# A change to a kernel

A Trainium2 kernel in raw Bass. Each change is traced through the code before it is run; then its result is given, and at the end why.

## The inputs

From the reference program:

~~~python
D_MODEL = 1024
BATCH = 1
SEQ = 256
DEPTH = 2
GRID_W = 64
CTX_LEN = 256
N_MIXERS = 4
Q_BLOCK = 128
ROPE_BASE = 10000.0
EPS = 1e-6
ADA_CHUNKS = 6
RET_HEADS = 4
RET_DK = D_MODEL // RET_HEADS
RET_DV = 2 * RET_DK
RET_CHUNK = 128
DIFF_HEADS = 8
DIFF_DH = D_MODEL // (2 * DIFF_HEADS)
DIFF_DV = 2 * DIFF_DH
NA_HEADS = 16
NA_DH = D_MODEL // NA_HEADS
NA_WIN_H = 8
NA_WIN_W = 16
MLA_HEADS = 16
MLA_Q_RANK = 256
MLA_KV_RANK = 128
MLA_NOPE = 64
MLA_ROPE = 32
MLA_V = 64
MLA_QK = MLA_NOPE + MLA_ROPE
FFN_HIDDEN = -(-8 * D_MODEL // (3 * 256)) * 256
N_MIXERS_2 = 2
D_FF = 4 * D_MODEL
CONV_WIDTH = 31
CONV_DIM = D_MODEL
MLSTM_INNER = 2 * D_MODEL
MLSTM_HEADS = 4
MLSTM_HEAD_DIM = MLSTM_INNER // MLSTM_HEADS
QKV_CONV_WIDTH = 5
CHUNK = 128
N_A = (DEPTH + 1) // 2
N_B = DEPTH // 2
ALPHA = (2 * DEPTH) ** 0.25
BETA = (8 * DEPTH) ** -0.25
LN_EPS = 1e-5
_drawn_inputs = setup_inputs
def setup_inputs(seed=0):
    out = dict(first_inputs(seed))
    for name, value in second_inputs(seed + 1).items():
        if name != "x":
            out[name + "_2"] = value
    return out
def setup_inputs(seed=0):
    import zlib
    import numpy as np
    out = dict(_drawn_inputs(seed))
    spreads = {}
    factors = {'ret_norm_g': 8.0,
     'diff_q_norm_g': 8.0,
     'diff_k_norm_g': 8.0,
     'diff_lambda': 8.0,
     'diff_subln_g': 24.052,
     'ada_b_2': 2.995,
     'conv_b_pw1_2': 8.0,
     'conv_b_dw_2': 8.0,
     'conv_ln_g_2': 35.719,
     'conv_ln_b_2': 41.824,
     'conv_b_pw2_2': 22.635,
     'ml_b_conv_2': 8.0,
     'ml_b_o_2': 26.115,
     'ml_gn_g_2': 28.546,
     'ml_skip_2': 28.586}
    for name, (base, spread) in spreads.items():
        noise = np.random.default_rng([zlib.crc32(name.encode()), seed]).standard_normal(out[name].shape)
        drawn = base * np.exp(spread * noise) if base else spread * noise
        out[name] = __import__('jax').numpy.asarray(drawn.astype(out[name].dtype))
    for name, factor in factors.items():
        out[name] = (out[name] * factor).astype(out[name].dtype)
    return out
~~~

## The kernel

This version passes the check below. Parts that the changes do not touch are left out, as marked.

~~~python
import math
from contextlib import ExitStack
import numpy as np
import concourse.bass as bass
from concourse import mybir
P = 128
D = 1024
LAT = 256
CTX = 256
TOK = LAT + CTX
DC = D // P
GRID_W = 64
# ... lines 13 to 37 left out
PHASES = [("ret_qk", 16), ("ret_v", 16), ("ret_g", 16), ("ret_out", 16), ("ffn0_in", 44), ("ffn0_out", 22),
          ("diff_q", 8), ("diff_k", 8), ("diff_v", 8), ("diff_out", 8), ("ffn1_in", 44), ("ffn1_out", 22),
          ("pw1", 16), ("pw2", 8),
# ... lines 41 to 43 left out
FIRST = {}
_n = 0
for _name, _count in PHASES:
    FIRST[_name] = _n
# ... lines 48 to 52 left out
BANK_PHASES = [("ret_v", 4, 4), ("ret_out", 1, 8), ("ffn0_out", 1, 8), ("diff_out", 1, 8),
               ("ffn1_out", 1, 8), ("pw2", 1, 8), ("mlp0a_out", 1, 8), ("mlp0b_out", 1, 8), ("ml_v", 4, 4),
# ... lines 55 to 67 left out
SLOTS = 4
# ... lines 69 to 152 left out
def program(nc, weights, ada, c_rows_d, x_t, ctx2_t, vecs_d, consts_d, ret_rope_d, ret_decay_d, diff_tab_d, lam_d,
# ... lines 154 to 159 left out
    MUL, ADD, SUB, MAX, MIN = ALU.mult, ALU.add, ALU.subtract, ALU.max, ALU.min
    ctx = ExitStack()
    with ctx:
# ... lines 163 to 166 left out
        RAW = at("w_raw", [P, SLOTS, 1024], 0)
        WHI = at("w_hi", [P, SLOTS, 1024], 16 * K, F32R)
        WLO = at("w_lo", [P, SLOTS, 1024], 32 * K, F32R)
# ... lines 170 to 239 left out
                eng.wait_ge(S("tile_done"), FIRST[ph] + tile0 + DC // per)
# ... lines 241 to 324 left out
        def S(name):
            held = SHARED[name][0] if name in SHARED else name
            if held not in sems:
                sems[held] = ctx.enter_context(nc.semaphore(held))
            return sems[held]
# ... lines 330 to 373 left out
                eng.wait_ge(S("tile_done"), FIRST[ph] + COUNT[ph] // groups * (group + 1))
# ... lines 375 to 389 left out
        def _(sp):
# ... lines 391 to 396 left out
            for n in range(ADA_FIRST):
                if n == 4:
                    for s in range(LOOKAHEAD):
                        sp.dma_start(RAW[:, s, :], weights[s]).then_inc(raw_full[s], 16)
                sp.dma_start(ADA_RAW[:, n, :], ada[n]).then_inc(S(f"ada_first{n // 2}"), 16)
            sp.dma_start(RAW[:, LOOKAHEAD, :], weights[LOOKAHEAD]).then_inc(raw_full[LOOKAHEAD], 16)
# ... lines 403 to 416 left out
            def load_early_ada(ph, n_ada, g0, area, ahead=None):
                n0 = FIRST[ph] + SLOTS + LOOKAHEAD
                for t in range(COUNT[ph]):
# ... lines 420 to 422 left out
                    sp.wait_ge(S("w_lo_done"), t + (n0 + 1 - SLOTS))
                    sp.dma_start(RAW[:, slot, :], weights[t + n0]).then_inc(raw_full[slot], 16)
# ... lines 425 to 428 left out
            def conv_shifts(p, blocks=range(4)):
                slot = p % CONV_RING
                sp.wait_ge(S("pw1_a_free"), p + 1)
                if p >= CONV_RING:
                    sp.wait_ge(S("conv_pe_done"), p - CONV_RING + 1)
                for i in blocks:
                    sp.dma_start(CSHIFT[:, slot, i, :], conv_shifted_rows(p, i)).then_inc(S(f"conv_shifted{slot}"), 16)
            def load_phase(ph, n_ada=0, g0=0, area=None, goes_on=False, at_tile=0):
                n0 = FIRST[ph] + SLOTS + LOOKAHEAD + at_tile
                total = COUNT[ph] - at_tile - (SLOTS + LOOKAHEAD if ph == PHASES[-1][0] else 0)
                if ph == "ffn0_in" and not at_tile:
                    total = n_ada
                paired = n_ada if goes_on or not n_ada else n_ada - 4
                def step(t, s, with_ada):
                    slot = (n0 + s) % SLOTS
                    sp.wait_ge(S("w_lo_done"), t + (n0 + 1 - SLOTS))
                    sp.dma_start(RAW[:, slot, :], weights[t + n0]).then_inc(raw_full[slot], 16)
                    if with_ada:
                        sp.wait_ge(S("ada_used"), t + (g0 + 1))
                        load_ada(t + (g0 + 2), s % 2, area)
                tiles(sp, paired, 4, lambda t, i, s: step(t, s, True))
                for t in range(paired, n_ada):
                    step(t, t, t < n_ada - 2)
                tiles(sp, total - n_ada, 4, lambda t, i, s: step(t + n_ada, s + n_ada, False))
            for slot in range(2):
                load_ada(slot, slot, AREA_A)
            for n in range(SLOTS, SLOTS + LOOKAHEAD):
                sp.wait_ge(S("w_lo_done"), n + 1 - SLOTS)
                sp.dma_start(RAW[:, n % SLOTS, :], weights[n]).then_inc(raw_full[n % SLOTS], 16)
            load_phase("ret_qk", 16, 0, AREA_A, goes_on=True)
            sp.wait_ge(S("silu_c_done"), 2)
            sp.dma_start(c_spill, C_ROWS[:, :, :]).then_inc(S("stored"), 16)
            load_phase("ret_v", 16, 16, AREA_A)
            load_phase("ret_g")
            sp.wait_ge(S("stored"), 16)
            sp.wait_ge(S("ret_y_done"), 16)
            rows_and_ada(32, 1, AREA_B)
            def next_rows():
                sp.wait_ge(S("ret_y_lo_done"), 16)
                load_rows(1, AREA_G)
            load_early_ada("ret_out", 16, 32, AREA_B, next_rows)
            sp.wait_ge(S("x_upd"), DC)
            sp.dma_start(x_spill, X[:, :, :]).then_inc(S("stored"), 16)
            sp.wait_ge(S("stored"), 32)
            sp.wait_ge(S("ada_used"), 48)
            for slot in range(2):
                sp.wait_ge(S("raw_done"), DC + 4 + 2 * slot)
                load_ada(48 + slot, slot, AREA_G)
            load_phase("ffn0_in", 32, 48, AREA_G)
            rows_and_ada(80, 3, AREA_G)
            load_phase("ffn0_in", 12, 80, AREA_G, at_tile=32)
            sp.wait_ge(S("tile_done"), FIRST["ffn0_out"])
            rows_and_ada(92, 3, AREA_B)
            sp.dma_start(X[:, :, :], x_spill).then_inc(S("x_back"), 16)
            load_early_ada("ffn0_out", 22, 92, AREA_B)
            load_phase("diff_q")
            load_phase("diff_k")
            load_phase("diff_v")
            load_phase("diff_out")
            load_phase("ffn1_in")
            rows_and_ada(114, 3, AREA_E)
            load_phase("ffn1_out", 6, 114, AREA_E)
            first = FIRST["pw1"] + SLOTS + LOOKAHEAD
            for t in range(COUNT["pw1"]):
                if t % 2 == 0 and t:
                    conv_shifts(t // 2 - 1)
                sp.wait_ge(S("w_lo_done"), first + t + 1 - SLOTS)
                sp.dma_start(RAW[:, (first + t) % SLOTS, :], weights[first + t]).then_inc(raw_full[(first + t) % SLOTS], 16)
            conv_shifts(DC - 1, range(2))
            load_phase("pw2")
            rows_and_ada(120, 3, AREA_F)
            load_phase("mlp0a_in", 16, 120, AREA_F, goes_on=True)
            load_phase("mlp0a_out", 16, 136, AREA_F, goes_on=True)
            load_phase("mlp0b_in", 16, 152, AREA_F, goes_on=True)
            load_phase("mlp0b_out", 8, 168, AREA_F)
            for ph, _ in PHASES[PHASES.index(("up", 64)):]:
                load_phase(ph)
            for t in range(2):
                for half in range(2):
                    sp.wait_ge(S("tok_out"), N("tok_out", 2 * t + half + 1))
                    sp.dma_start(out_d[:, t, half, :], ZTOK[:, t, half, :]).then_inc(S("stored"), 16)
            sp.wait_ge(S("stored"), 32 + 4 * 16)
        @block.gpsimd
        def _(pool):
            pool.wait_ge(S("h_lo_done"), 4)
            pool.dma_start(ROPE[:, :, :, :], ret_rope_d).then_inc(S("rope_in"), 16)
            for t in range(16):
                if t == 4:
                    pool.dma_start(TMP[:, 0:1024], ret_decay_d[:, 0:2, :].rearrange("p a n -> p (a n)")).then_inc(S("decay_in"), 16)
                    pool.dma_start(TMP[:, 1024:2048], ret_decay_d[:, 4:6, :].rearrange("p a n -> p (a n)"))\
                        .then_inc(S("decay_in"), 16)
                pool.wait_ge(S("qk_lat"), t + 1)
                pool.tensor_tensor(QK[:, t, 0:LAT], QK[:, t, 0:LAT], tmp(4)[:, t % 2 * LAT:(t % 2 + 1) * LAT], ADD)\
                    .then_inc(S("qk_rope_done"), 1)
            pool.wait_ge(S("tile_done"), FIRST["ffn0_out"] + COUNT["ffn0_out"])
            pool.dma_start(DTAB[:, :], diff_tab_d).then_inc(S("diff_tab_in"), 16)
            pool.dma_start(DLAM[:, :], lam_d).then_inc(S("diff_tab_in"), 16)
            own = Chain(pool, S("pool_own"))
            pool.wait_ge(S("dtok_tab"), 2)
            for g in range(3):
                for i in range(4):
                    pool.wait_ge(S("dtok_row"), 4 * g + i + 1)
                    if g and i == 0:
                        pool.wait_ge(S("dtok_turn"), 4 * g)
                    if g == 0:
                        table = DGTAB[:, 0, i // 2, 0:64]
                    elif i < 2:
                        table = DGTAB[:, 1, i, 0:64]
                    else:
                        table = DTAB[:, 384:448]
                    pool.tensor_tensor(by_map(DXC[:, i, :]), by_map(DXR[:, i, :]),
                                       table.unsqueeze(1).broadcast_to([P, 8, DIFF_DH]), MUL).then_inc(S("dtok_cos"), 1)
            pool.wait_ge(S("h_lo_done"), 3 * DC)
            pool.dma_start(X[:, :, LAT:TOK], ctx2_t).then_inc(S("x_in"), 16)
            pool.dma_start(CTAB[:, :], conv_tab_d).then_inc(S("conv_tab_in"), 16)
            for a in range(2 * DIFF_HEADS):
                pool.wait_ge(S("d_inverse"), N("d_inverse", a + 1))
                pool.tensor_scalar(D_MIX[:, a:a + 1], D_S0[:, a:a + 1], D_R1[:, a:a + 1], DCOL[:, 0:1], MUL, MUL)\
# ... lines 547 to 557 stand in the diff
                    def tile(t, i, s, done=done):
                        pool.wait_ge(S("m_sq_done"), t + (done + 1))
                        pool.wait_ge(S("m_hi_done"), t + (done + 1))
                        pool.tensor_tensor(mlo[:, t, 0:T], tmp(s % 2, T), mhi[:, t, 0:T].bitcast(F32), SUB)\
                            .then_inc(S("mlp_free"), 1)
                    tiles(pool, COUNT[ph], 8, tile)
            relu_lo(0, TOK)
            pool.wait_ge(S("h_lo_done"), 7 * DC)
            pool.dma_start(X[:, 0:3, LAT:TOK], w_gate_d).then_inc(S("ml_tables_in"), 16)
            pool.wait_ge(S("z_free"), MLC)
            pool.dma_start(z_spill, MZ[:, :, :]).then_inc(S("z_spilled"), 16)
            for g in range(4):
                pool.wait_ge(S("vt_tr"), 4 * g + 1)
                if g:
                    pool.wait_ge(S("v_spilled"), 16 * g)
                part = slice(512 * g, 512 * (g + 1))
                pool.dma_start(v_spill[:, :, part], MV[:, :, part]).then_inc(S("v_spilled"), 16)
            pool.wait_ge(S("v_spilled"), 64)
            pool.wait_ge(S("gate_mm"), 16)
            pool.dma_start(BO[:, :], b_o_d).then_inc(S("ml_tables_in"), 16)
            for g in range(4):
                pool.wait_ge(S("o_done"), 4 * (g + 1))
                pool.dma_start(o_spill[:, :, 1024 * g:1024 * (g + 1)], MOG[:, g % 2, :, :])\
                    .then_inc(S(f"o_spilled{g % 2}"), 16)
            pool.wait_ge(S("xcl_done"), N("xcl_done", 1))
            pool.dma_start(xc_spill, XC[:, :, 0:LAT]).then_inc(S("xcl_spilled"), 16)
            pool.wait_ge(S("xcl_spilled"), N("xcl_spilled", 16))
            pool.dma_start(ROWS[0:36, R_SEL, :], sel_d).then_inc(S("sel_in"), 16)
            pool.wait_ge(S("rows_done"), 1)
            pool.dma_start(tmp(4)[:, 256:512], consts_d[2:4].rearrange("a p n -> p a n")).then_inc(S("tri_in"), 16)
            pool.wait_ge(S("tile_done"), FIRST["ml_q"] + COUNT["ml_q"])
            pool.wait_ge(S("v_spilled"), 64)
            pool.dma_start(MV2[:, :, :], v_spill).then_inc(S("v_back"), 16)
            pool.wait_ge(S("rb_copy"), 8)
            for g in range(2):
                pool.wait_ge(S(f"o_spilled{g}"), 32)
            pool.wait_ge(S("ml_cols_copy"), 1)
            for h in range(ML_HEADS):
                if h == 1:
                    pool.wait_ge(S("head_done"), 2)
                elif h == 3:
                    pool.wait_ge(S("head_done"), 4)
                pool.dma_start(MO2(h)[:, :, :, :], o_by_head[:, :, :, h, :])\
                    .then_inc(S("o_third_back" if h == 2 else "o_back"), 16)
            pool.dma_start(XCL[:, :, :], xc_spill).then_inc(S("xcl_back"), 16)
            pool.wait_ge(S("ml_scores_done"), ML_HEADS)
            pool.dma_start(MZ2[:, :, :], z_spill).then_inc(S("z_back"), 16)
            for c in range(MLC):
                pool.wait_ge(S("ml_y_hi"), c + 1)
                pool.tensor_tensor(MYLO[:, c, :], tmp(c % 4, LAT), MYHI[:, c, :].bitcast(F32), SUB)\
                    .then_inc(S("ml_y_lo"), 1)
            pool.wait_ge(S("ml_y_raw"), MLC)
            pool.dma_start(LNROWS[:, :, :], ln_rows_d).then_inc(S("ln_rows_in"), 16)
            relu_lo(1, LAT)
        @block.tensor
        def _(pe):
# ... lines 614 to 618 left out
            def w(slot, a, n):
                return WHI[:, slot, a:a + n], WLO[:, slot, a:a + n]
# ... lines 621 to 631 left out
            def turn_over(n, bank):
                for _ in range(n):
                    mm(PS[bank][:, 0:256], ONES[:, :], VECS[:, 0:256], start=True, stop=True)
            def half_rows(g0, banks, m, j, between):
                for s in range(LOOKAHEAD):
                    pe.wait_ge(S("w_lo_done"), g0 + s + 1)
# ... lines 638 to 649 left out
                            last.then_inc(S("tile_done"), 1)
            def half_cols(ph, hi, lo, ready, ready_base, bank_left, j, tail, steps, opening=0):
                g0, n = FIRST[ph], COUNT[ph]
                for st, cols in STREAMS:
                    for k in range(opening):
                        pe.wait_ge(S("w_lo_done"), g0 + k + 1)
# ... lines 656 to 660 left out
                            last.then_inc(S("tile_done"), 1)
                ready_base = ready_base + opening
                for k in range(opening, n - tail):
                    slot = (g0 + k) % SLOTS
                    pe.wait_ge(S("w_lo_done"), g0 + k + 1)
# ... lines 666 to 673 left out
                    last.then_inc(S("tile_done"), 1)
                pe.wait_ge(S("w_lo_done"), g0 + n)
# ... lines 676 to 691 left out
                        last.then_inc(S("tile_done"), tail)
# ... lines 693 to 731 left out
            def gemm_rows(ph, T, m, free, body=8, granted=0, upd0=None, half=None, ahead=LOOKAHEAD,
# ... lines 733 to 736 left out
                def tile(t, i, s):
                    slot, bank = (g0 + s) % SLOTS, s % 8
                    pe.wait_ge(S("w_lo_done"), t + (g0 + 1))
# ... lines 740 to 744 left out
                    last.then_inc(S("tile_done"), 1)
                for s in range(ahead):
                    if half is None and not lows_by_chunk:
                        pe.wait_ge(S("w_lo_done"), g0 + s + 1)
# ... lines 749 to 758 left out
                            last.then_inc(S("tile_done"), 1)
# ... lines 760 to 772 left out
            def gemm_cols(ph, T, hi, lo, ready, ready_base, bank_left=None):
                g0, n = FIRST[ph], COUNT[ph]
                for k in range(n):
                    slot = (g0 + k) % SLOTS
                    pe.wait_ge(S("w_lo_done"), g0 + k + 1)
# ... lines 778 to 785 left out
                    last.then_inc(S("tile_done"), 1)
            def gemm_tokens(ph, group, n_k, hi, lo, n_t, bank0, first_wait, between):
                g0 = FIRST[ph] + group * n_k
                for k in range(n_k):
                    slot = (g0 + k) % SLOTS
                    pe.wait_ge(S("w_lo_done"), g0 + k + 1)
# ... lines 792 to 800 left out
                    last.then_inc(S("tile_done"), 1)
# ... lines 802 to 823 left out
            turn_over(4, 3)
# ... lines 825 to 839 left out
            turn_over(1, 3)
            first_columns(0)
            turn_over(5, 3)
# ... lines 843 to 851 left out
            for g in range(4):
                for k in range(DC):
                    tile = FIRST["ret_v"] + 4 * g + k // 2
                    if k % 2 == 0:
                        pe.wait_ge(S("w_lo_done"), tile + 1)
# ... lines 857 to 867 left out
                        last.then_inc(S("tile_done"), 1)
# ... lines 869 to 905 left out
            turn_over(2, 3)
# ... lines 907 to 923 left out
            turn_over(2, 2)
# ... lines 925 to 929 left out
            def d_products(g, chunk, between):
                ph, tile0, per = D_TILES[g]
                for k in range(DC):
                    tile = FIRST[ph] + tile0 + k // per
                    if k % per == 0:
                        pe.wait_ge(S("w_lo_done"), tile + 1)
# ... lines 936 to 945 left out
                        last.then_inc(S("tile_done"), 1)
# ... lines 947 to 990 left out
            turn_over(3, 2)
# ... lines 992 to 1032 left out
            def do_out(k, banks):
                slot = (FIRST["diff_out"] + k) % SLOTS
                pe.wait_ge(S("w_lo_done"), FIRST["diff_out"] + k + 1)
# ... lines 1036 to 1042 left out
                    last.then_inc(S("tile_done"), 1)
# ... lines 1044 to 1063 left out
            turn_over(7, 1)
# ... lines 1065 to 1069 left out
            gemm_cols("ffn1_out", LAT, FHI1, FLO1, "f_lo_done", FFN_C)
            def pw1_bank(t):
                return 3 * (t // 2 % 2) + t % 2
            def conv_bank(p):
                return 3 * (p % 2) + 2
            def pw1_tile(t):
                pe.wait_ge(S("w_lo_done"), FIRST["pw1"] + t + 1)
                if t >= 4:
                    pe.wait_ge(S("pw1_a_free" if t % 2 else "pw1_gate_free"), t // 2 - 1)
                for k in range(DC):
                    last = split_mm(PS[pw1_bank(t)][:, :], w((FIRST["pw1"] + t) % SLOTS, k * P, P),
                                    (HHI[:, k, :], HLO[:, k, :]), k == 0, k == DC - 1)
                last.then_inc(S("tile_done"), 1)
            def conv_taps(p):
                if p >= 2:
                    pe.wait_ge(S("conv_z_done"), p - 1)
                if p in (0, DC - 1):
                    turn_over(6 if p == 0 else 4, conv_bank(p))
                pe.wait_ge(S("conv_sets_done"), N("conv_sets_done", p + 1))
                shifted = f"conv_shifted{p % CONV_RING}"
                pe.wait_ge(S(shifted), N(shifted, 64 * (p // CONV_RING + 1)))
                for n in range(PE_SETS[p]):
                    for i in range(4):
                        out = PS[conv_bank(p)][32 * i:32 * i + 32, :].rearrange("p (r w) -> p r w", w=GRID_W)
                        last = mm(out, CSETS[:, 4 * p + n, i, :], conv_rows(CSHIFT[:, :, i, :], p, CONV_SHIFTS * n),
                                  start=n == 0, stop=n == PE_SETS[p] - 1)
                last.then_inc(S("conv_pe_done"), 1)
            def conv_feature_sum(c):
                pe.wait_ge(S("conv_z_done"), c + 1)
                last = mm(PS[6][:, :], ONES[:, :], CZ[:, c, :], start=c == 0, stop=c == DC - 1)
                if c == DC - 1:
                    last.then_inc(S("ln_sum_done"), 1)
            def opening_part(s, k, cols):
                return split_mm(PS[pw1_bank(s)][:, cols], w((FIRST["pw1"] + s) % SLOTS, k * P, P),
                                (HHI[:, k, cols], HLO[:, k, cols]), k == 0, k == DC - 1)
            for s in range(2):
                pe.wait_ge(S("w_lo_done"), FIRST["pw1"] + s + 1)
                pe.wait_ge(S("x_upd"), 24 + s + 1)
                for k in range(DC):
                    opening_part(s, k, C_COLS)
            for k in range(DC):
                pe.wait_ge(S("h_lo_done"), 4 * DC + k + 1)
                for s in range(2):
                    last = opening_part(s, k, L_COLS)
                    if k == DC - 1:
                        last.then_inc(S("tile_done"), 1)
            for t in range(2, 16):
                pw1_tile(t)
                if t % 2 and t < 13:
                    conv_taps(t // 2 - 1)
                elif t >= 6 and t % 2 == 0:
                    conv_feature_sum(t // 2 - 3)
            conv_taps(DC - 3)
            conv_taps(DC - 2)
# ... lines 1124 to 1130 stand in the diff
                pe.wait_ge(S("sq_done"), sq_at(4) + i + 1)
                mm(PS[CZ_BANKS[i // DC]][:, L_COLS], ONES[:, :], cz_square(i), start=i % DC == 0, stop=i % DC == DC - 1)\
                    .then_inc(S("sq_used"), 1)
            turn_over(6, 0)
            pe.wait_ge(S("std_done"), std_at(4) + 2)
            half_cols("pw2", HHI, HLO, "cz_lo_done", 0, None, 2, 2, lambda i: ln_steps(i, 2, 32), opening=OPENING)
            def tok_block(ph, hi, lo, half, s, t, stop):
                n_half = COUNT[ph] // 2
                slot = (FIRST[ph] + n_half * half + s) % SLOTS
                tok = slice(t * P, (t + 1) * P)
                for kk in range(2):
                    k = 2 * s + kk
                    last = split_mm(PS[2 * t + half][:, :], (hi[:, k, tok], lo[:, k, tok]),
                                    w(slot, 512 * kk, 512), k == 0, stop and kk == 1)
                return last
            def out_tokens(relu0, free0):
                g0, n_half = FIRST["mlp1_out"], MLP_HALF_C
                def block(half, s, t):
                    return tok_block("mlp1_out", MHI1, MLO1, half, s, t, s == n_half - 1)
                for half in range(2):
                    tail = 0 if half == 0 else LOOKAHEAD
                    for s in range(n_half - tail):
                        pe.wait_ge(S("w_lo_done"), g0 + n_half * half + s + 1)
                        if half == 0:
                            pe.wait_ge(S("mlp_free"), free0 + 2 * s + 2)
                        for t in range(2):
                            if s == 0:
                                pe.wait_ge(S("m_relu_done"), relu0 + 2 * t + half + 1)
                            last = block(half, s, t)
                        last.then_inc(S("tile_done"), 1)
                for s in range(n_half - LOOKAHEAD, n_half):
                    pe.wait_ge(S("w_lo_done"), g0 + n_half + s + 1)
                    last = block(1, s, 0)
                last.then_inc(S("y_tok"), 1)
                for s in range(n_half - LOOKAHEAD, n_half):
                    last = block(1, s, 1)
                last.then_inc(S("y_tok"), 1)
            def turn_normed():
                for t in range(2):
                    turn_over(2 + 2 * t, 0)
                    pe.wait_ge(S("zn_dve"), N("zn_dve", t + 1))
                    pe.wait_ge(S("zn_act"), N("zn_act", t + 1))
                    for c in range(DC):
                        last = nc.tensor.transpose(PS[4 + 2 * t + c // 4][:, c % 4 * P:(c % 4 + 1) * P],
                                                   ZD[:, t, c // 4, c % 4 * P:(c % 4 + 1) * P], IDENT[:, :])
                        if c % 4 == 3:
                            last.then_inc(S("zn_turned"), 1)
            def mlp(j, T, q, m, xbase):
                if j:
                    turn_normed()
                    turn_over(3, 0)
                mhi, mlo = (MHI, MLO) if j == 0 else (MHI1, MLO1)
                for n, (ph_in, ph_out, done) in enumerate(MLP_PARTS[j]):
                    before = done + 8 * (2 * j + n)
# ... lines 1185 to 1207 left out
            for n in range(LOOKAHEAD, COUNT["up"]):
# ... lines 1209 to 1212 left out
                if kind == "g":
# ... lines 1214 to 1216 left out
                    pe.wait_ge(S("w_lo_done"), g0 + n + 2)
# ... lines 1218 to 1221 left out
                            last.then_inc(S("tile_done"), 1)
                else:
                    pe.wait_ge(S("w_lo_done"), g0 + n + 1)
# ... lines 1225 to 1229 left out
                last.then_inc(S("tile_done"), 1)
            def quarter(ph, g, ready, free, between):
                of_keys = ph == "ml_k"
                for k in range(MLC):
                    tile = FIRST[ph] + 8 * g + k // 2
                    if k % 2 == 0:
                        pe.wait_ge(S("w_lo_done"), tile + 1)
# ... lines 1237 to 1250 left out
                        last.then_inc(S("tile_done"), 1)
# ... lines 1252 to 1366 left out
            for o in range(MLC):
# ... lines 1368 to 1373 left out
                for half in range(2):
                    n = 2 * o + half
                    tile = FIRST["ml_q"] + n
                    pe.wait_ge(S("w_lo_done"), tile + 1)
# ... lines 1378 to 1382 left out
                    last.then_inc(S("tile_done"), 1)
# ... lines 1384 to 1446 left out
            for s in range(n_half):
                for f in range(4 + 2 * s, min(6 + 2 * s, MLC)):
                    turn_h(f)
                pe.wait_ge(S("w_lo_done"), g0 + s + 1)
# ... lines 1451 to 1455 left out
                last.then_inc(S("tile_done"), 1)
# ... lines 1457 to 1463 left out
            for s in range(n_half - 2):
                pe.wait_ge(S("w_lo_done"), g0 + n_half + s + 1)
                for t in range(2):
                    last = down_block(1, s, t)
                last.then_inc(S("tile_done"), 1)
            for s in range(n_half - 2, n_half):
                pe.wait_ge(S("w_lo_done"), g0 + n_half + s + 1)
# ... lines 1471 to 1473 left out
                down_block(1, s, 1).then_inc(S("tile_done"), 1)
            mlp(1, LAT, 7, 7, 32 + 8 + 16)
        @block.scalar
        def _(act):
# ... lines 1478 to 1480 left out
            def hi(n, slot, first=False):
                act.wait_ge(raw_full[slot], raw_full_value(n, slot))
                if not first:
                    act.wait_ge(S("tile_done"), n - LOOKAHEAD)
                f(WHI[:, slot, :], RAW[:, slot, :], ACT.Copy).then_inc(S("w_hi_done"), 1)
# ... lines 1486 to 1488 left out
            def whole_ahead(ph, t):
# ... lines 1490 to 1492 left out
                act.wait_ge(S("tile_done"), n - LOOKAHEAD)
                f(WFULL[:, slot, 0:512], RAW[:, slot, 0:512], ACT.Copy).then_inc(S("w_hi_done"), 1)
# ... lines 1495 to 1635 left out
                act.wait_ge(S("tile_done"), t + (FIRST["ret_g"] + 1))
# ... lines 1637 to 1640 left out
            act.wait_ge(S("tile_done"), 15 + (FIRST["ret_g"] + 1))
# ... lines 1642 to 1721 left out
                        act.wait_ge(S("tile_done"), t + (FIRST[ph] + 1))
# ... lines 1723 to 1838 left out
            for t in range(16):
                p = t // 2
                hi_ahead("pw1", t, t)
                if t % 2 == 0:
                    act.wait_ge(S("tile_done"), FIRST["pw1"] + t + 1)
                    if p >= 2:
                        act.wait_ge(S("pw1_a_free"), p - 1)
                    f(tmp(3 + p % 2), PS[3 * (p % 2)][:, :], ACT.Sigmoid, bias=vec("b_pw1", 8 + p))\
                        .then_inc(S("pw1_gate_free"), 1)
# ... lines 1848 to 1871 left out
            hi_ahead("pw2", 0, 0)
# ... lines 1873 to 1885 left out
            for t in range(1, COUNT["pw2"] - 1):
                hi_ahead("pw2", t, t)
            def mlp(j, T, q, m, ln):
                if j == 0:
                    ln_halves("pw2", q, m, 2, ln, fused_shift)
# ... lines 1891 to 1902 left out
                        act.wait_ge(S("tile_done"), t + (FIRST[ph] + 1))
# ... lines 1904 to 1932 left out
                    act.wait_ge(S("tile_done"), FIRST["up"] + n + 1)
                    f(XMHI[:, t, :], PS[t % 4][:, :], ACT.Copy).then_inc(S("up_hi_done"), 1)
                elif kind == "z":
                    act.wait_ge(S("tile_done"), FIRST["up"] + n + 1)
# ... lines 1937 to 1956 left out
            act.wait_ge(S("tile_done"), FIRST["ml_v"])
# ... lines 1958 to 1972 left out
                act.wait_ge(S("tile_done"), FIRST["ml_o"] + 48 + k + 1)
# ... lines 1974 to 1999 left out
                act.wait_ge(S("tile_done"), FIRST["ml_k"] + 24 + n + 1)
# ... lines 2001 to 2110 left out
        def _(dve):
            V = nc.vector
            own = Chain(dve, S("dve_own"))
            def lo(n, slot):
                dve.wait_ge(S("w_hi_done"), n + 1)
                V.tensor_tensor(WLO[:, slot, :], RAW[:, slot, :], WHI[:, slot, :].bitcast(F32), SUB)\
                    .then_inc(S("w_lo_done"), 1)
            def lo_ahead(ph, t, s):
                n0 = FIRST[ph] + LOOKAHEAD
                lo(t + n0, (n0 + s) % SLOTS)
            def whole_ahead(ph, t):
                n = t + FIRST[ph] + LOOKAHEAD
                slot = n % SLOTS
                dve.wait_ge(S("w_hi_done"), n + 1)
                V.tensor_copy(WFULL[:, slot, 512:1024], RAW[:, slot, 512:1024]).then_inc(S("w_lo_done"), 1)
# ... lines 2126 to 2173 left out
            def modulate(m, T, scale, shift, normed=True, weight_low=None):
                for c in range(DC + 1):
# ... lines 2176 to 2186 left out
                    if g >= 0:
                        dve.wait_ge(S("h_hi_done"), m * DC + g + 1)
                        for st, cols in streams(T):
                            low = HLO[:, g, cols] if T == TOK else HHI[:, g, C_COLS]
                            last = V.scalar_tensor_tensor(low, hbuf(g)[:, cols], shift(g, st),
                                                          HHI[:, g, cols].bitcast(F32), ADD, SUB)
# ... lines 2193 to 2211 left out
                        dve.wait_ge(S("tile_done"), FIRST[ph] + COUNT[ph] - tail)
# ... lines 2213 to 2227 left out
                    dve.wait_ge(S("tile_done"), FIRST[ph] + COUNT[ph])
# ... lines 2229 to 2240 left out
            def lat_lo(c, j, shift):
                dve.wait_ge(S("lat_hi"), N("lat_hi", DC * j + c + 1))
                V.scalar_tensor_tensor(HLO[:, c, L_COLS], hbuf(c)[:, L_COLS], shift(c, 0),
                                       HHI[:, c, L_COLS].bitcast(F32), ADD, SUB).then_inc(S("lat_lo"), 1)
            def ctx_modulate(m, scale, shift, low=None):
                for c in range(DC + 1):
# ... lines 2247 to 2252 left out
                    if g >= 0:
                        dve.wait_ge(S("h_hi_done"), m * DC + g + 1)
                        V.scalar_tensor_tensor(HLO[:, g, C_COLS], hbuf(g)[:, C_COLS], shift(g, 1),
                                               HHI[:, g, C_COLS].bitcast(F32), ADD, SUB).then_inc(S("h_lo_done"), 1)
# ... lines 2257 to 2282 left out
            def ln_halves(ph, q, m, j, ln, layer, gate, scale, shift):
# ... lines 2284 to 2293 left out
                for c in range(DC):
                    V.tensor_tensor(X[:, c, L_COLS], X[:, c, L_COLS], tmp(2)[:, L_COLS], SUB).then_inc(S("lat_centered"), 1)
# ... lines 2296 to 2310 left out
                for c in range(DC):
                    V.tensor_tensor(X[:, c, C_COLS], X[:, c, C_COLS], tmp(2)[:, C_COLS], SUB).then_inc(S("z_centered"), 1)
# ... lines 2313 to 2320 left out
            def log_sigmoid(q, x, a, e, u, l, t1, out, weights=None):
# ... lines 2322 to 2328 left out
                own(V.tensor_tensor(e, e, t1, SUB))
# ... lines 2330 to 2340 left out
                own(V.tensor_tensor(out, a, e, SUB))
# ... lines 2342 to 2378 left out
            def first_low(k):
                cols = slice(k * P, (k + 1) * P)
                if k == 0:
                    dve.wait_ge(S("w_hi_done"), LOOKAHEAD)
                last = V.tensor_tensor(WLO[:, 0:LOOKAHEAD, cols], RAW[:, 0:LOOKAHEAD, cols],
                                       WHI[:, 0:LOOKAHEAD, cols].bitcast(F32), SUB)
                if k == DC - 1:
                    last.then_inc(S("w_lo_done"), LOOKAHEAD)
            for g in range(ADA_GROUPS):
# ... lines 2388 to 2394 left out
                for c in (2 * g, 2 * g + 1):
# ... lines 2396 to 2398 left out
                    V.tensor_tensor(HLO[:, c, :], hbuf(c), HHI[:, c, :].bitcast(F32), SUB).then_inc(S("h_lo_done"), 1)
            dve.wait_ge(S("silu_c_done"), 2)
            dve.wait_ge(S("rope_in"), 16)
            dve.wait_ge(S("w_lo_done"), LOOKAHEAD)
# ... lines 2403 to 2407 left out
                dve.wait_ge(S("tile_done"), FIRST["ret_qk"] + t + 1)
# ... lines 2409 to 2472 left out
            def ret_lo(c):
                dve.wait_ge(S("ret_y_hi_done"), c + 1)
                V.tensor_tensor(YLO[:, c, :], RG[:, c, :], YHI[:, c, :].bitcast(F32), SUB)\
# ... lines 2476 to 2516 left out
            def ffn(layer, T, q, m, x0):
# ... lines 2518 to 2524 left out
                def tile(t, i, s, t0=0):
                    p = i * 4 + (s // 2 + t0 // 2)
                    raw, gate = tmp(s // 2 % 2, T), tmp(3 + s // 2 % 2, T)
                    if layer == 1:
                        dve.wait_ge(S("tile_done"), t + (FIRST[ph] + 1))
# ... lines 2530 to 2540 left out
                        V.tensor_tensor(flo[:, p, 0:T], raw, fhi[:, p, 0:T].bitcast(F32), SUB)\
# ... lines 2542 to 2545 left out
                    if s % 2:
                        dve.wait_ge(S("tile_done"), t + (FIRST[ph] + t0 + 1))
# ... lines 2548 to 2550 left out
                        V.tensor_tensor(flo[:, p, 0:T], raw, fhi[:, p, 0:T].bitcast(F32), SUB)\
# ... lines 2552 to 2562 left out
                else:
# ... lines 2564 to 2567 left out
                    for t in range(FFN_C):
# ... lines 2569 to 2581 left out
                        if 1 <= c <= DC:
                            dve.wait_ge(S("c4_hi"), N("c4_hi", c))
                            V.scalar_tensor_tensor(HLO[:, c - 1, C_COLS], hbuf(c - 1)[:, C_COLS], shift(c - 1, 1),
                                                   HHI[:, c - 1, C_COLS].bitcast(F32), ADD, SUB)
                    def lat_low(c):
                        dve.wait_ge(S("h_hi_done"), 4 * DC + c + 1)
                        V.scalar_tensor_tensor(HLO[:, c, L_COLS], hbuf(c)[:, L_COLS], shift(c, 0),
                                               HHI[:, c, L_COLS].bitcast(F32), ADD, SUB).then_inc(S("h_lo_done"), 1)
# ... lines 2590 to 2663 left out
            own(V.tensor_tensor(DCOL[:, 0:1], DCOL[:, 3:4], DCOL[:, 2:3], SUB))
# ... lines 2665 to 2689 left out
            def d_head_rstd(i, cols):
                dve.wait_ge(S("d_std"), N("d_std", i + 1))
                own(V.reciprocal(D_RSTD[:, cols], D_VAR[:, cols]))
            for n in range(23, 26):
                d_low(n)
            for u in range(2):
                for m in range(2):
                    d_maximum(u, m)
            d_inverse(0)
            d_probs(0)
            d_low(26)
            v_copies(4)
            for u in range(2, 17):
                if u < 16:
                    d_maximum(u, 0)
                d_inverse(u - 1)
                if u < 16:
                    d_maximum(u, 1)
                d_probs(u - 1)
                if u == 16:
                    V.scalar_tensor_tensor(D_EPS, D_S0, EPS, D_S0, MUL, MUL)
                if u >= 6 and u % 2 == 0:
                    d_head_sum((u - 6) // 2)
            d_head_var(6, slice(0, 12))
            d_head_rstd(0, slice(0, 12))
            def do_scale(h):
                for n in (2 * h, 2 * h + 1):
                    last = V.tensor_scalar(DO[:, n, :], DO[:, n, :], D_RSTD[:, n:n + 1], None, MUL)
                last.then_inc(S("d_scaled"), 1)
            def do_lo(i):
                bank, heads = DO_TURNS[i]
                n = len(heads)
                part = slice(heads[0], heads[0] + n)
                dve.wait_ge(S("do_hi_done"), i + 1)
                V.scalar_tensor_tensor(DOLO[:, part, :].rearrange("p h n -> p (h n)"), PS[bank][:, 0:n * LAT],
                                       DCOL[:, 1:2], DOHI[:, part, :].rearrange("p h n -> p (h n)").bitcast(F32),
                                       MUL, SUB).then_inc(S("do_lo_done"), n)
            for h in range(4):
                do_scale(h)
            d_head_sum(6)
            do_lo(0)
            d_head_sum(7)
            d_head_var(8, slice(12, 16))
            do_lo(1)
            for h in range(4, 6):
                do_scale(h)
            d_head_rstd(1, slice(12, 16))
            for h in range(6, 8):
                do_scale(h)
            for i in range(2, 5):
                do_lo(i)
            weights_only("diff_out", less=1)
            residual("diff_out", LAT, 1, 2, 16)
            last_weight("diff_out")
# ... lines 2744 to 2749 stand in the diff
                edge = GRID_W - CONV_PAD
                V.scalar_tensor_tensor(rows[:, :, CONV_PAD:CONV_PAD + GRID_W], a, vec("b_pw1", p), g, ADD, MUL)
                V.scalar_tensor_tensor(rows[:, CONV_ROWS:CONV_ALL - 1, CONV_PAD + GRID_W:CONV_PITCH],
                                       a[:, CONV_ROWS + 1:CONV_ALL, 0:CONV_PAD], vec("b_pw1", p),
                                       g[:, CONV_ROWS + 1:CONV_ALL, 0:CONV_PAD], ADD, MUL)
                V.scalar_tensor_tensor(rows[:, CONV_ROWS + 1:CONV_ALL, 0:CONV_PAD],
                                       a[:, CONV_ROWS:CONV_ALL - 1, edge:GRID_W], vec("b_pw1", p),
                                       g[:, CONV_ROWS:CONV_ALL - 1, edge:GRID_W], ADD, MUL)\
                    .then_inc(S("pw1_a_free"), 1)
                dve.wait_ge(S("pw1_a_free"), p + 1)
            lo_ahead("pw1", 0, 0)
            lo_ahead("pw1", 1, 1)
            dve.wait_ge(S("conv_tab_in"), N("conv_tab_in", 16))
            def conv_sets(p):
                n = 4 * PE_SETS[p]
                V.tensor_tensor(CSETS[:, 4 * p:4 * p + PE_SETS[p], :, :].rearrange("p n i c -> p (n i) c"),
                                CTAB[:, 0:32].unsqueeze(1).broadcast_to([P, n, 32]),
                                CTAB[:, 32 + 32 * p:32 + 32 * p + n].unsqueeze(2).broadcast_to([P, n, 32]), MUL)\
                    .then_inc(S("conv_sets_done"), 1)
            def conv_z(p):
                dve.wait_ge(S("conv_pe_done"), p + 1)
                V.tensor_tensor(CZ[:, p, :], CACC[:, 2 * (p % 2), :], PS[3 * (p % 2) + 2][:, :], ADD)\
                    .then_inc(S("conv_z_done"), 1)
# ... lines 2773 to 2781 stand in the diff
                    lo_ahead("pw1", t, t)
                first = CONV_SHIFTS * PE_SETS[p] + ACT_TAPS
                for n, j in enumerate(range(first, CONV_W)):
                    acc = (acc0, acc1)[n % 2].rearrange("p (r w) -> p r w", w=GRID_W)
                    x_j, w_j = conv_rows(CIN, p, j), vec("w_dw", p * CONV_W + j)
                    if n < ACT_TAPS:
                        dve.wait_ge(S("conv_first"), N("conv_first", ACT_TAPS * p + n + 1))
                    ins = V.scalar_tensor_tensor(acc, x_j, w_j, acc, MUL, ADD)
                    own.at += 1
# ... lines 2791 to 2796 stand in the diff
                own(V.tensor_tensor(acc0, acc0, acc1, ADD))
                if p < DC - 1:
                    conv_sets(p + 1)
# ... lines 2800 to 2805 stand in the diff
                own(V.tensor_scalar(tmp(2)[:, cols], PS[6][:, cols], 1.0 / D, None, MUL))
                for c in range(DC):
                    V.tensor_tensor(CZ[:, c, cols], CZ[:, c, cols], tmp(2)[:, cols], SUB).then_inc(S("z_centered"), 1)
            dve.wait_ge(S("z_centered"), 2 * DC)
            def cz_inverse(st):
                dve.wait_ge(S("std_done"), std_at(4) + st + 1)
                inverse_row(STREAMS[st][1])
# ... lines 2813 to 2818 stand in the diff
                    V.tensor_tensor(CZ[:, c, cols], CZ[:, c, cols], tmp(2)[:, cols], MUL).then_inc(S("cz_norm"), 1)
                if s >= 2:
                    c, cols = CZ_STEPS[s - 2]
                    dve.wait_ge(S("cz_hi_done"), s - 1)
                    V.tensor_tensor(HLO[:, c, cols], tmp(s % 2)[:, cols], HHI[:, c, cols].bitcast(F32), SUB)\
                        .then_inc(S("cz_lo_done"), 1)
                if s == 8:
                    lo_ahead("pw2", 0, 0)
            def norm_gains(g, b, j, layer, first, used=(0, 1)):
                a = layer * 2 * ADA_TILES
                sc, sh = (MOD[:, a + 2 * DC * k:a + 2 * DC * (k + 1)] for k in (first + 1, first))
                gain, bias = vec(g, 8 * j, DC), vec(b, 8 * j, DC)
                f_gain, f_bias = FUSE[:, 0:2 * DC], FUSE[:, 2 * DC:4 * DC]
                a_gain, a_bias = FUSE[:, 4 * DC:5 * DC], FUSE[:, 5 * DC:6 * DC]
                for st in used:
                    V.tensor_tensor(f_gain[:, st::2], sc[:, st::2], gain, MUL)
                    V.tensor_tensor(f_bias[:, st::2], sc[:, st::2], bias, MUL)
                V.tensor_scalar(a_gain, gain, ALPHA, None, MUL)
                own(V.tensor_scalar(a_bias, bias, ALPHA, None, MUL))
                for st in used:
                    own(V.tensor_tensor(f_bias[:, st::2], f_bias[:, st::2], sh[:, st::2], ADD))
            lo_ahead("pw2", 1, 1)
            for c in range(DC):
                if c == 4:
                    lo_ahead("pw2", 2, 2)
                for st, cols in STREAMS:
                    g = mod(2, 2, c, st)
                    own(V.tensor_tensor(FUSE[:, 0:1], vec("b_pw2", c), g, MUL))
                    last = V.tensor_scalar(X[:, c, cols], X[:, c, cols], ALPHA, FUSE[:, 0:1], MUL, ADD)
                    own(last)
            norm_gains("ln1_g", "ln1_b", 0, 2, 3)
            for t in range(3, COUNT["pw2"] - 2):
                lo_ahead("pw2", t, t)
            def tok_sum(z, g, t, half, rest):
                z = z[:, t, half, :]
                own(V.tensor_tensor(halves(z), halves(PS[2 * t + half][:, :]), gate_row(g, half), MUL))
                own(V.tensor_tensor(z, z, rest, ADD))
            def tok_stats(z, t, half):
                own(V.bn_stats(ZSTAT[:, t, 6 * half:6 * half + 6], z[:, t, half, :]))
            def turned(t, half):
                return PS[4 + 2 * t + half][:, :]
            def tok_var(t):
                V.bn_aggr(ZCOL[:, t, 0:2], ZSTAT[:, t, :]).then_inc(S("tok_var"), 1)
            def tok_centered(t, half):
                z = ZTOK[:, t, half, :]
                V.scalar_tensor_tensor(z, z, ZCOL[:, t, 0:1], LNROWS[:, 2, 512 * half:512 * half + 512], SUB, MUL)
            def tok_out(t, half):
                z = ZTOK[:, t, half, :]
                V.scalar_tensor_tensor(z, z, ZCOL[:, t, 3:4], LNROWS[:, 3, 512 * half:512 * half + 512], MUL, ADD)\
                    .then_inc(S("tok_out"), 1)
            def tok_rstd(t):
                dve.wait_ge(S("tok_std"), N("tok_std", t + 1))
                own(V.reciprocal(ZCOL[:, t, 3:4], ZCOL[:, t, 2:3]))
            def tok_norm():
                for t in range(2):
# ... lines 2874 to 2898 left out
            def down_features():
# ... lines 2900 to 2903 left out
                def low(g):
                    part = slice(2 * g, 2 * g + 2)
                    dve.wait_ge(S("f1_hi"), N("f1_hi", g + 1))
                    V.tensor_tensor(HHI[:, part, LAT + P:TOK], FRAW[1][:, part, :], HHI[:, part, P:LAT].bitcast(F32), SUB)\
                        .then_inc(S("h_lo_done"), 2)
                for b in range(2):
# ... lines 2910 to 2914 left out
                    V.tensor_tensor(HHI[:, part, LAT:LAT + P], FRAW[0][:, part, :], HHI[:, part, 0:P].bitcast(F32), SUB)
# ... lines 2916 to 2942 left out
            def mlp(j, T, q, m, ln, x0):
# ... lines 2944 to 2947 left out
                else:
                    norm_modulate(ln, q, m, T, ("pw2", 2, 2))
# ... lines 2950 to 2954 left out
                            dve.wait_ge(S("tile_done"), t + (FIRST[ph] + 1))
# ... lines 2956 to 2996 left out
                                dve.wait_ge(S("tile_done"), FIRST[ph_out] + MLP_HALF_C)
# ... lines 2998 to 3008 left out
            for n in range(COUNT["up"]):
# ... lines 3010 to 3014 left out
                if kind == "x":
                    dve.wait_ge(S("up_hi_done"), t + 1)
                    V.tensor_tensor(XMLO[:, t, :], PS[t % 4][:, :], XMHI[:, t, :].bitcast(F32), SUB)\
# ... lines 3018 to 3020 left out
            dve.wait_ge(S("tile_done"), FIRST["up"] + COUNT["up"])
# ... lines 3022 to 3051 left out
            def x_lo(k):
                dve.wait_ge(S("xc_hi_done"), k + 1)
                V.tensor_tensor(XMLO[:, k, :], XC[:, k, :], XMHI[:, k, :].bitcast(F32), SUB).then_inc(S("xc_lo_done"), 1)
# ... lines 3055 to 3127 left out
                dve.wait_ge(S("tile_done"), FIRST["ml_q"] + 2 * o + 2)
# ... lines 3129 to 3147 left out
            own(V.tensor_tensor(R(R_DIFF), R(R_IN), R(R_SUM), SUB))
# ... lines 3149 to 3283 left out
                    dve.wait_ge(S("tile_done"), FIRST["down"] + MLC // 2)
# ... lines 3285 to 3292 left out
            dve.wait_ge(S("tile_done"), FIRST["down"] + COUNT["down"])
# ... lines 3294 to 3340 left out
def kernel(**inputs):
# ... lines 3342 to 3354 left out
    ret, diff, pw1 = a["ret_w_in"][0], a["diff_w_in"][0], a["conv_w_pw1_2"][0]
    up, w_q = a["ml_w_up_2"][0], a["ml_w_q_2"][0]
    parts = [_rows(ret[:, :2048]), _col_halves(ret[:, 2048:4096]), _rows(ret[:, 4096:]), _cols(a["ret_w_out"][0]),
             *ffn(0), _cols(diff[:, :1024]), _col_halves(diff[:, 1024:2048]), _col_halves(diff[:, 2048:]), _cols(a["diff_w_out"][0]), *ffn(1),
             _pairs(_rows(pw1[:, D:]), _rows(pw1[:, :D])), _cols(a["conv_w_pw2_2"][0]), *mlp(0),
# ... lines 3360 to 3433 left out
~~~

## The check

Each version is built for the chip and then run in the instruction-level simulator with its race detector on. The run must end, and the outputs must be finite and agree with the reference within bounds. A version can fail by a data race, a semaphore race, a deadlock, NaN or inf, wrong values, a read of memory that it has not written, or a refusal by the build. The simulator fills memory that was never written with NaN and refuses most reads of bytes that still belong to an earlier tile.

## Change 1, to the kernel above

~~~diff
--- before.py
+++ after.py
@@ -547,11 +547,6 @@
                     .then_inc(S("d_mix"), 1)
             pool.wait_ge(S("tile_done"), FIRST["ffn1_out"] + CTX2_AT + DC + 2)
             own(pool.memset(CIN[:, :, :], 0.0))
-            for n in (FIRST["pw2"] + 1, FIRST["pw2"] + 2):
-                pool.wait_ge(S("w_lo_done"), n)
-                pool.wait_ge(S("w_hi_done"), n + 1)
-                pool.tensor_tensor(WLO[:, n % SLOTS, :], RAW[:, n % SLOTS, :], WHI[:, n % SLOTS, :].bitcast(F32), SUB)\
-                    .then_inc(S("w_lo_done"), 1)
             def relu_lo(j, T):
                 mlo, mhi = (MLO, MHI) if j == 0 else (MLO1, MHI1)
                 for ph, _, done in MLP_PARTS[j]:
@@ -1124,7 +1119,6 @@
             conv_feature_sum(DC - 3)
             conv_taps(DC - 1)
             conv_feature_sum(DC - 2)
-            turn_over(3, 0)
             conv_feature_sum(DC - 1)
             turn_over(3, 0)
             for i in range(2 * DC):
@@ -2744,6 +2738,8 @@
             ffn(1, LAT, 3, 3, 24)
             dve.wait_ge(S("pool_own"), CONV_ZERO)
             def conv_input(p):
+                dve.wait_ge(S("tile_done"), FIRST["pw1"] + 2 * p + 2)
+                dve.wait_ge(S("pw1_gate_free"), p + 1)
                 ps, gate = PS[3 * (p % 2) + 1], tmp(3 + p % 2)
                 rows = CIN[:, p % CONV_RING, 0:CONV_IN].rearrange("p (r w) -> p r w", w=CONV_PITCH)
                 a, g = (x[:, :].rearrange("p (r w) -> p r w", w=GRID_W) for x in (ps, gate))
@@ -2773,9 +2769,8 @@
             conv_sets(0)
             for p in range(DC):
                 t = 2 * p + 1
-                dve.wait_ge(S("tile_done"), FIRST["pw1"] + t + 1)
-                dve.wait_ge(S("pw1_gate_free"), p + 1)
-                conv_input(p)
+                if p < DC - 1:
+                    conv_input(p)
                 acc0, acc1 = CACC[:, 2 * (p % 2), :], CACC[:, 2 * (p % 2) + 1, :]
                 if 0 < p < DC - 1:
                     lo_ahead("pw1", t - 1, t - 1)
@@ -2791,6 +2786,8 @@
                     ins.then_inc(S("dve_own"), 1)
                     if n:
                         dve.wait_ge(S("dve_own"), own.at - 1)
+                if p == DC - 2:
+                    conv_input(DC - 1)
                 if p == DC - 1:
                     conv_z(p - 1)
                 dve.wait_ge(S("dve_own"), own.at)
@@ -2800,6 +2797,7 @@
                 if 0 < p < DC - 1:
                     conv_z(p - 1)
             conv_z(DC - 1)
+            lo_ahead("pw1", 14, 14)
             dve.wait_ge(S("conv_z_done"), 8)
             dve.wait_ge(S("ln_sum_done"), 1)
             for _, cols in STREAMS:
@@ -2813,6 +2811,7 @@
             cz_inverse(0)
             for s in range(len(CZ_STEPS) + 2):
                 if s == OPENING:
+                    lo_ahead("pw1", 15, 15)
                     cz_inverse(1)
                 if s < len(CZ_STEPS):
                     c, cols = CZ_STEPS[s]
~~~

### Trace

1. The hunks in order.
   - Pool loses two low-part subtractions, tiles FIRST["pw2"]+1 and +2, with their waits on `w_lo_done` and `w_hi_done` and two increments of `w_lo_done`.
   - PE loses one `turn_over(3, 0)` into PS[0].
   - `conv_input(p)` gains the waits on `tile_done` and `pw1_gate_free`.
   - The DVE loop over p drops those waits and calls `conv_input(p)` only for p < 7.
   - `conv_input(7)` moves into iteration p = 6, after its taps.
   - `lo_ahead("pw1", 14, 14)` comes after `conv_z(DC - 1)`.
   - `lo_ahead("pw1", 15, 15)` comes at `s == OPENING`, before `cz_inverse(1)`.

2. Do the new DVE lows cover the removed Pool tiles? Write F for FIRST["pw1"] and L for LOOKAHEAD, whose value is not printed. `lo_ahead` lowers tile F+L+t. The DVE does t = 0 and 1 before the loop, then t-1 and t for p = 1..6, that is 2,3 up to 12,13. After iteration 6 begins, tiles through F+L+13 are lowered, so `w_lo_done` is F+L+14. `lo_ahead("pw2", 0, 0)` lowers F+16+L. The missing two are F+L+14 and F+L+15. Pool's tiles were F+17 and F+18, which matches L = 3. Every tile is lowered once, and the count is preserved. The slot is (n0+s) % SLOTS, the same as n % SLOTS.

3. Are the new operands legal? `lo` is the existing subtraction of SBUF tensors on the vector engine, with `w_hi_done` n+1 awaited. The WLO slot is free once ACT's high part ran, because ACT waited `tile_done` n - LOOKAHEAD. Nothing new here for space or memory.

4. Removed `turn_over(3, 0)`: it wrote PS[0] columns 0..255 from ONES and VECS and incremented nothing. An identical call remains after `conv_feature_sum(DC - 1)`. No wait counted on it.

5. Can `conv_input(7)` in iteration 6 obtain its waits? It needs `tile_done` F+16 and `pw1_gate_free` 8. PE's tile 14 needs `w_lo_done` F+15 and `pw1_gate_free` 6. Tile 15 needs `w_lo_done` F+16 and `pw1_a_free` 6. Between them stands `conv_feature_sum(4)`, needing `conv_z_done` 5, which `conv_z(4)` gives at the end of iteration 5. Lows through F+16 (with L = 3) were made earlier in iteration 6. The ACT gate for p = 7 needs `tile_done` F+15 and `pw1_a_free` 6. None of these visible waits needs anything later in iteration 6, so they are met as far as the printed lines go.

6. Does the earlier `conv_input(7)` overwrite data in use? Before, it followed `conv_z(5)`, which waits `conv_pe_done` 6, hence for `conv_taps(5)` and the shift copies of p = 5 that read CIN. Now it precedes `conv_z(5)`. If CONV_RING is 2, CIN slot 1 would still be open to the DMA reads of p = 5. CONV_RING's value is left out. Likewise `pw1_a_free` 8 now comes before `conv_z(5)` has read CACC[:, 2, :], and whether ACT's first taps of p = 7 wait for `conv_z_done` is in left-out lines. Both remain possible hazards, not shown ones.

7. Who else waits on the `w_lo_done` increments that Pool used to give? The SP loop over pw1 tiles has `first = FIRST["pw1"] + SLOTS + LOOKAHEAD` and `sp.wait_ge(S("w_lo_done"), first + t + 1 - SLOTS)`, which is F+L+t+1.
   - t = 0: F+L+1, met by `lo_ahead("pw1", 0, 0)`.
   - t = 7: F+L+8, met in iteration p = 3, which lowers t = 6 and 7.
   - t = 13: F+L+14, met by `lo_ahead("pw1", 13, 13)` in iteration 6.
   - t = 14: F+L+15, needing tile F+L+14, now lowered only by `lo_ahead("pw1", 14, 14)`.
   - t = 15: F+L+16, now given only by `lo_ahead("pw1", 15, 15)`.

   The relation does not depend on L.

8. What stands behind those waits on the SP queue? After the loop comes `conv_shifts(DC - 1, range(2))`, which issues blocks 0 and 1 of p = 7. The SP passes its waits in program order, so these two copies cannot be issued until the waits for t = 14 and t = 15 are met.

9. Who needs the copies? `conv_taps(7)` has `pe.wait_ge(S(shifted), N(shifted, 64 * (p // CONV_RING + 1)))`. That is four copies of 16 for each use of the slot. The SP gives two of the four for p = 7; the issuer of the other two is in left-out lines. The Trainium skill's DMA page says that only the full increment of 16 means a copy's data has landed, and here two whole copies are missing, 32 short. So `conv_taps(7)` does not run, and `conv_pe_done` stays at 7.

10. Who needs `conv_pe_done` 8? `conv_z(DC - 1)` on the DVE: `dve.wait_ge(S("conv_pe_done"), p + 1)` with p = 7. The new `lo_ahead("pw1", 14, 14)` is printed after that call, on the same queue. The cycle is:
    - SP, t = 14, waits for `w_lo_done` F+L+15;
    - DVE gives it only after `conv_z(7)`;
    - `conv_z(7)` waits for `conv_taps(7)`;
    - `conv_taps(7)` waits for the two copies behind SP's t = 14.

    Could another queue break it? The only other giver in this stretch was the Pool loop that the change deletes. Pool's remaining `relu_lo` increments `mlp_free`. Later DVE lows for pw2 stand behind the same `conv_z(7)`. The old Pool lows waited only on `w_lo_done` and `w_hi_done`, so they let SP go on without taps 7.

11. Even past that, t = 15 would need `lo_ahead("pw1", 15, 15)`, which is behind `dve.wait_ge(S("conv_z_done"), 8)` and `ln_sum_done`. These also need taps 7, so the cycle closes a second time.

12. Weighing: the circular wait SP → DVE → PE → SP follows from printed lines on every schedule. A race on CIN or CACC in iteration 6 would be met earlier, but it rests on the unprinted CONV_RING and on ACT lines. The certain fault ranks first. The forecast is that the run stops with SP at the pw1 load t = 14, DVE in `conv_z(7)` and PE in `conv_taps(7)`.

Verdict before the run: it deadlocks (chance of passing: 3 in 100).

### Result

The version deadlocked.

~~~text
DeadlockException: Deadlock detected!
simulate(): machine quiescent with 46 timeline(s) still parked — deadlock:
  core 0 I-1158: parked on SemWait { wait: SyncWait { sync_type: semaphore, id: 119, ant_name: Some("w_lo_done"), wait_mode: sem_ge_imm, wait_value: Some(246), wait_reg: None }, receive_overhead_ns: 0 }
  core 0 I-18084: parked on SemWait { wait: SyncWait { sync_type: semaphore, id: 245, ant_name: Some("z_centered"), wait_mode: sem_ge_imm, wait_value: Some(1), wait_reg: None }, receive_overhead_ns: 8 }
  core 0 I-2056: parked on SemWait { wait: SyncWait { sync_type: semaphore, id: 149, ant_name: Some("m_sq_done"), wait_mode: sem_ge_reg, wait_value: None, wait_reg: Some("Pool_tmp_2053") }, receive_overhead_ns: 8 }
  core 0 I-23025: parked on SemWait { wait: SyncWait { sync_type: semaphore, id: 133, ant_name: Some("conv_pe_done"), wait_mode: sem_ge_imm, wait_value: Some(8), wait_reg: None }, receive_overhead_ns: 7 }
  core 0 I-8585: parked on SemWait { wait: SyncWait { sync_type: semaphore, id: 131, ant_name: Some("decay_used"), wait_mode: sem_ge_imm, wait_value: Some(196), wait_reg: None }, receive_overhead_ns: 29 }
[cut]
~~~

## Trying a fix

Steps 7 to 11 found it: `w_lo_done` 246 is SP's wait at t = 14 (228 + 3 + 15), and `conv_pe_done` 8 is the wait in `conv_z(7)`. Both late DVE lows must precede `conv_z(DC - 1)`; moving only 14 leaves t = 15 waiting for 247.

~~~diff
--- before.py
+++ after.py
@@ -2797,6 +2797,7 @@
                 if 0 < p < DC - 1:
                     conv_z(p - 1)
+            lo_ahead("pw1", 14, 14)
+            lo_ahead("pw1", 15, 15)
             conv_z(DC - 1)
-            lo_ahead("pw1", 14, 14)
             dve.wait_ge(S("conv_z_done"), 8)
             dve.wait_ge(S("ln_sum_done"), 1)
@@ -2812,5 +2813,4 @@
             for s in range(len(CZ_STEPS) + 2):
                 if s == OPENING:
-                    lo_ahead("pw1", 15, 15)
                     cz_inverse(1)
                 if s < len(CZ_STEPS):
~~~

DVE reached `conv_z(7)` in the run, so it reaches the two lows. They raise `w_lo_done` to 246 and 247, which frees SP for the last copies and PE for taps 7. Each tile is still lowered once, in order. The lows need ACT's high parts through tile 246, likely complete because a parked wait names `z_centered`. A race from the early `conv_input(7)` remains possible, but that code has already run without a report. Chance of passing: 87 in 100.

The patched version passed the check.

The run confirms the patched order in the simulator; it was not run on a chip. The cycle is cured. What is given up is the placing of both lows behind `conv_z(DC - 1)`. "must precede" is too strong: issuing the last `conv_shifts` before SP's wait at t = 14 would also open the cycle, as far as the printed lines go. That ACT's high parts were complete was a guess at left-out lines.

## Why change 1 failed

The rule comes from the code: each queue stops at an unmet wait, so an increment must not stand behind anything that needs work queued after the wait for it. Before the change, Pool's own queue gave both counts without waiting for the last taps, so SP could pass t = 14 and t = 15. A chip would hang too (not run); the Trainium skill's page on debugging hangs lists unsatisfiable semaphore waits as a cause.

The trace in hindsight. The forecast of the trace was right, and steps 7 to 10 decided it. Step 2 took L = 3 from the deleted Pool tiles, and the parked wait confirms it. Step 9 rests on an unseen issuer for the other two copies, but half the count missing is enough. Step 6 left CIN and CACC open over the unprinted CONV_RING and ACT lines. The patched version keeps that early `conv_input(7)`, and the race detector reported nothing there; the printed lines alone do not show what orders it. Step 11's second closing is gone too, because the low of t = 15 also moved.

To carry over. When low-part work moves from one engine's queue to another, take each wait on its semaphore and check whether anything queued behind that wait is needed by what now precedes the increment.
